# A change to a kernel

A Trainium2 kernel in Tile. Each change is traced through the code before it is run; then its result is given, and at the end why.

## The inputs

From the reference program:

~~~python
D_MODEL = 1024
BATCH = 1
SEQ = 256
DEPTH = 2
PLE_DIM = 256
D_FF = 2816
EPS = 1e-6
MLA_HEADS = 8
MLA_NOPE = 64
MLA_ROPE = 32
MLA_V = 64
MLA_Q_RANK = 384
MLA_KV_RANK = 256
ROPE_BASE = 10000.0
Q_BLOCK = 128
GLA_HEADS = 4
GLA_DK = 64
GLA_DV = 128
GLA_GATE_RANK = 16
GLA_TAU = 16.0
GLA_CHUNK = 64
RG_WIDTH = 512
RG_BLOCKS = 8
RG_CONV = 4
RG_C = 8.0
S5_GROUP = 16
S5_GROUPS = 32
S5_STATE = 64
S5_WIDTH = S5_GROUP * S5_GROUPS
EVEN_MIX_WIDTH = MLA_HEADS * MLA_V + GLA_HEADS * GLA_DV
ODD_MIX_WIDTH = RG_WIDTH + S5_WIDTH
EVEN_IN_SPLITS = [MLA_Q_RANK, MLA_KV_RANK, MLA_ROPE,
                  GLA_HEADS * GLA_DK, GLA_HEADS * GLA_DK, GLA_HEADS * GLA_DV,
                  GLA_GATE_RANK, GLA_HEADS * GLA_DV]
EVEN_IN_WIDTH = sum(EVEN_IN_SPLITS)
ODD_IN_SPLITS = [RG_WIDTH, RG_WIDTH, S5_WIDTH]
ODD_IN_WIDTH = sum(ODD_IN_SPLITS)
N_EVEN = (DEPTH + 1) // 2
N_ODD = DEPTH // 2
kernel_name = 'hybrid_mla_gla_rglru_s5_macaron'
_first_inputs = setup_inputs
~~~

The reference program's inputs, by name, type and shape:

~~~text
x: float32 [1, 256, 1024]
p: float32 [2, 1, 256, 256]
ffn_a_norm: float32 [2, 1024]
ffn_a_w1: float32 [2, 1024, 2816]
ffn_a_w3: float32 [2, 1024, 2816]
ffn_a_w2: float32 [2, 2816, 1024]
mix_norm: float32 [2, 1024]
ffn_b_norm: float32 [2, 1024]
ffn_b_w1: float32 [2, 1024, 2816]
ffn_b_w3: float32 [2, 1024, 2816]
ffn_b_w2: float32 [2, 2816, 1024]
ple_norm: float32 [2, 1024]
ple_w_gate: float32 [2, 1024, 1024]
ple_w_up: float32 [2, 256, 1024]
ev_w_in: float32 [1, 1024, 2224]
mla_q_norm: float32 [1, 384]
mla_w_q_up: float32 [1, 384, 768]
mla_kv_norm: float32 [1, 256]
mla_w_kv_up: float32 [1, 256, 1024]
gla_w_gate_up: float32 [1, 16, 256]
gla_b_gate: float32 [1, 256]
gla_out_norm: float32 [1, 128]
ev_w_out: float32 [1, 1024, 1024]
od_w_in: float32 [1, 1024, 1536]
rg_conv_w: float32 [1, 4, 512]
rg_conv_b: float32 [1, 512]
rg_w_a: float32 [1, 8, 64, 64]
rg_b_a: float32 [1, 512]
rg_w_i: float32 [1, 8, 64, 64]
rg_b_i: float32 [1, 512]
rg_lambda: float32 [1, 512]
s5_a_re: float32 [1, 32, 64]
s5_a_im: float32 [1, 32, 64]
s5_log_dt: float32 [1, 32]
s5_b_re: float32 [1, 32, 64, 16]
s5_b_im: float32 [1, 32, 64, 16]
s5_c_re: float32 [1, 32, 16, 64]
s5_c_im: float32 [1, 32, 16, 64]
s5_d: float32 [1, 32, 16]
s5_w_glu: float32 [1, 512, 512]
s5_b_glu: float32 [1, 512]
od_w_out: float32 [1, 1024, 1024]
final_norm: float32 [1024]
~~~

## The kernel

This version passes the check below. Parts that the changes do not touch are left out, as marked.

~~~python
import math
from contextlib import ExitStack
import numpy as np
import concourse.bass as bass
import concourse.tile as tile
from concourse import mybir
from concourse.masks import make_identity
from concourse._compat import with_exitstack
F32 = mybir.dt.float32
F32R = mybir.dt.float32r
BF16 = mybir.dt.bfloat16
I32 = mybir.dt.int32
AF = mybir.ActivationFunctionType
ALU = mybir.AluOpType
AX = mybir.AxisListType
P = 128
D = 1024
S = 256
KD = D // P
FF = 2816
NF = FF // P
PD = 256
EPS = 1e-6
DEPTH = 2
CH = 1024
W2_PARTS = ((0, 8), (8, 16), (16, 22))
NH, NOPE, ROPE, MV = 8, 64, 32, 64
GH, DK, DV, CK = 4, 64, 128, 64
ATT_SCALE = (NOPE + ROPE) ** -0.5
TAU = 16.0
RG_C = 8.0
NST = 16
MAGIC = 12582912.0
L4 = 4
NM = S // L4
STAGES = ["ffn_a0", "mix0", "ffn_b0", "ple0", "ffn_a1", "mix1", "ffn_b1", "ple1"]
def tiles_kxm(w, ms):
    K, M = w.shape
    return w.reshape(K // P, P, M // P, P).transpose(1, 2, 0, 3)[:, list(ms)]
def rows_kxm(w):
    return w.reshape(-1, P, w.shape[1]).transpose(1, 0, 2)
def state_tiles(a):
    t = a.reshape(4, 4, 2, 64, *a.shape[2:])
    t = np.moveaxis(t, (1, 0, 2, 3), (2, 3, 0, 1))
    return t.reshape(P, NST, *a.shape[2:])
CST = {}
M_SIDE = 1
F_SIDE = 16
ORDER = "r0 m0 s0 r1 m1 s1 o0 r2 m2 c0 o1 c1 r3 c2 c3 m3 b0 g0 b1 s2 b2 b3 s3 d g1 g2 g3 o2 e0 o3 y0 y2 e2 u0 h2 h0 f u1 z0 p0 p1 z2 p2 p3"
ODD_HALF = 0
RC_ENG = "vector"
EVEN_ORDER = "a x w0 w1 X Q0 d Q2 k Q4 Q6 K0 w2 V K2 e s0 q0 q1 l0 t0 w3 t1 l1 v0 t2 v1 t3 s4 v2 q2 o0 v3 o1 t4 q3 t5 t6 t7 v4 v5 u0 v6 v7 g y0 y2 u1 p0 p1 p2 p3"
UP1 = True
PLE_BUFS = 4
START_ENG = "PE", "Activation", "DVE"
WARM = 9
STATS = {0: range(KD)}
START = 3
CONST_GAP = 0
X_GAP = 192
G_GAP = {"mix0": 832, "ple0": 832, "mix1": 960, "ple1": 832}
W0B = 2
LAG = 3
PLE_DVE = 5
FIN0 = "vector"
LATE = 5, 8
EARLY = 3, 7
def pack(inp):
    w, names = [], []
    def put(a, name=None):
        w.append(np.ascontiguousarray(a).reshape(P, -1))
        names.append(name)
# ... lines 73 to 79 left out
    for st in STAGES:
# ... lines 81 to 98 left out
        elif i % 2 == 0:
# ... lines 100 to 107 left out
            for k in range(0, KD, 2):
                put(rows_kxm(gv)[:, k : k + 2], f"gv{k // 2}")
            qu = inp["mla_w_q_up"][0].reshape(384, NH, NOPE + ROPE)
            qu = np.concatenate([qu, qu[:, :, NOPE:][:, :, swap]], 2).reshape(384, NH * P)
            for h in range(0, NH, 2):
                put(tiles_kxm(qu, [h, h + 1]), f"qu{h}")
            kv = inp["mla_w_kv_up"][0].reshape(256, NH, NOPE + MV)
            put(tiles_kxm(kv[:, :, :NOPE].reshape(256, 512), range(4)), "ku")
            put(rows_kxm(kv[:, :, NOPE:].reshape(256, 512)), "vu")
            for k in range(0, KD, 2):
                put(rows_kxm(gr)[:, k : k + 2], f"gr{k // 2}")
            for m in range(KD):
                put(tiles_kxm(inp["ev_w_out"][0], [m]))
        else:
            win = inp["od_w_in"][0]
            for name, t in ((None, win[:, 1024:1536]), ("r", win[:, 512:1024]), ("g", win[:, :512])):
                for m in range(4):
                    put(tiles_kxm(t, [m]), name and f"{name}{m}")
            for m in range(0, 4, 2):
                put(tiles_kxm(inp["s5_w_glu"][0], [m, m + 1]), f"z{m}")
            for m in range(KD):
                put(tiles_kxm(inp["od_w_out"][0], [m]))
    sizes = {}
    off = n = 0
    for a, name in zip(w, names):
        sizes[n if name is None else name] = off, a.shape[1]
        off += a.size
        n += name is None
# ... lines 136 to 138 left out
    def col(name, a):
        nonlocal n
        CST[name] = n
        n += a.shape[1]
        cst.append(a)
# ... lines 144 to 155 left out
    col("s5_d", np.tile(inp["s5_d"][0].reshape(4, 4, 32).transpose(2, 1, 0).reshape(32, NST), (4, 1)))
# ... lines 157 to 180 left out
class Kernel:
    def __init__(self, ctx, tc, ins, out, sizes):
        self.tc, self.nc, self.ins, self.out = tc, tc.nc, ins, out
        pool = lambda name, bufs, **k: ctx.enter_context(tc.tile_pool(name=name, bufs=bufs, **k))
        self.cp = pool("const", 1)
        self.rawp = pool("raw", 5)
        self.wp = pool("wsplit", 5)
        self.xp = pool("x", 1)
        self.tp = pool("tmp", 2)
        self.ps = pool("ps", 1, space=bass.MemoryType.PSUM)
        self.sizes, self.wi, self.uid = sizes, 0, 0
        self.gap(self.cp, CONST_GAP)
        self.gap(self.xp, X_GAP)
    def name(self, s):
        self.uid += 1
        return f"{s}_{self.uid}"
    def t(self, pool, shape, tag, dt=F32, **k):
        return pool.tile(list(shape), dt, tag=tag, name=self.name(tag), **k)
    def gap(self, pool, n):
        if n:
            self.t(pool, [P, n // 4], "gap")
    def c(self, name, i=0, n=1):
        a = CST[name] + i
        return self.cst[:, a : a + n]
    def fetch(self, name=None, pool=None, parts=1):
# ... lines 206 to 210 left out
        raw = self.t(self.rawp, [P, CH], "raw")
        wh = self.t(pool or self.wp, [P, CH], "wh", F32R)
        wl = self.t(pool or self.wp, [P, CH], "wl", F32R)
        src = self.ins["w"][off : off + P * n].rearrange("(p n) -> p n", p=P)
        for i in range(parts):
            sl = slice(i * n // parts, (i + 1) * n // parts)
            nc.sync.dma_start(raw[:, sl], src[:, sl])
            yield
            nc.scalar.copy(wh[:, sl], raw[:, sl])
            self.last_split = nc.vector.tensor_sub(wl[:, sl], raw[:, sl], wh[:, sl].bitcast(F32))
            self.w = wh, wl
            yield
    def weights(self, name=None, pool=None, parts=1):
        for _ in self.fetch(name, pool, parts):
            pass
        return self.w
    def psum(self):
        return self.t(self.ps, [P, 512], "mm", bufs=5)
    def aux(self):
        return self.t(self.ps, [P, 512], "aux", bufs=3)
    def mm3(self, out, w, c, n, xh, xl, start, stop):
        mm = self.nc.tensor.matmul
        wh, wl = w[0][:, c : c + n], w[1][:, c : c + n]
        mm(out, wh, xh, start=start, stop=False)
        mm(out, wh, xl, start=False, stop=False)
        mm(out, wl, xh, start=False, stop=stop)
    def proj(self, out, w, c0, x, nk):
        for k in range(nk):
            self.mm3(out, w, c0 + k * P, P, x[0][:, k, :], x[1][:, k, :], k == 0, k == nk - 1)
    def first4(self, x, kn, kb):
        ws = [self.weights() for _ in range(4)]
        pts = [self.psum()[:, :S] for _ in range(4)]
        for k in range(KD):
            if k == kn:
                Rt = self.end_norm()
            if k == kb:
                R = self.spread(Rt)
            for j in range(4):
                self.mm3(pts[j], ws[j], k * P, P, x[0][:, k, :], x[1][:, k, :], k == 0, k == KD - 1)
        if kb == KD:
            R = self.spread(Rt)
        self.Rt = Rt
        return pts, R
    def split(self, hi, lo, src):
        self.nc.scalar.copy(hi, src)
        self.nc.vector.tensor_sub(lo, src, hi.bitcast(F32))
    def begin_norm(self, norm, buf):
        self.norm, self.acc = norm, None
        self.nx = self.xtiles(buf)
    def xtiles(self, buf):
        return [self.t(self.xp, [P, KD, S], f"x{part}{buf}", F32R) for part in "hl"]
    def h_done(self, m, eng=None):
        self.feed(m)
        self.stat(m, eng)
    def feed(self, m):
        nc, hm, g = self.nc, self.h[:, m, :], self.c(self.norm, m)
        xh, xl = self.nx[0][:, m, :], self.nx[1][:, m, :]
        nc.scalar.mul(xh, hm, g)
        nc.vector.scalar_tensor_tensor(out=xl, in0=hm, scalar=g, in1=xh.bitcast(F32), op0=ALU.mult, op1=ALU.subtract)
    def stat(self, m, eng=None, square=None):
        nc = self.nc
        eng = eng or nc.vector
        sq = self.t(self.tp, [P, S], "sq")
        if square is None:
            nc.scalar.activation(sq, self.h[:, m, :], AF.Square)
        else:
            square.tensor_mul(sq, self.h[:, m, :], self.h[:, m, :])
        if self.acc is None:
            self.acc = sq
        else:
            acc = self.t(self.tp, [P, S], "acc")
            eng.tensor_add(acc, self.acc, sq)
            self.acc = acc
    def rsqrt(self, eng, y, ms, t):
        eng.tensor_scalar(out=y.bitcast(I32), in0=ms.bitcast(I32), scalar1=-0.5, scalar2=float(0x5F3759DF - 2**30 - 2**22), op0=ALU.mult, op1=ALU.add)
        column = y.shape[1] == 1
        for _ in range(3):
            if column:
                eng.tensor_scalar(out=t, in0=y, scalar1=y, scalar2=ms, op0=ALU.mult, op1=ALU.mult)
                last = eng.tensor_scalar(out=y, in0=t, scalar1=1.5, scalar2=y, op0=ALU.add, op1=ALU.mult)
                continue
            eng.tensor_mul(t, y, y)
            eng.tensor_mul(t, t, ms)
            if eng is self.nc.vector:
                last = eng.scalar_tensor_tensor(out=y, in0=t, scalar=1.5, in1=y, op0=ALU.add, op1=ALU.mult)
            else:
                eng.tensor_scalar_add(t, t, 1.5)
                last = eng.tensor_mul(y, y, t)
        return last
    def end_norm(self):
        return self.root(self.summed())
    def summed(self):
        nc = self.nc
        pt = self.aux()
        for i in range(2):
            nc.tensor.matmul(pt[:, 2 * i : 2 * i + 2], self.acc[:, i * P : (i + 1) * P], self.ones[:, 0:2], start=True, stop=True)
        return pt
    def root(self, pt):
        nc = self.nc
        ms, t, Rt = (self.t(self.tp, [P, 2], n) for n in ("ms", "rt", "Rt"))
        nc.vector.tensor_scalar(out=ms, in0=pt[:, 0:4:2], scalar1=-0.5 / D, scalar2=-0.5 * EPS, op0=ALU.mult, op1=ALU.add)
        self.norm_end = self.rsqrt(nc.gpsimd, Rt, ms, t)
        return Rt
    def spread(self, Rt):
        pt = self.aux()[:, :S]
        for i in range(2):
            self.nc.tensor.transpose(pt[:, i * P : (i + 1) * P], Rt[:, i : i + 1].to_broadcast([P, P]), self.ident)
        R = self.t(self.tp, [P, S], "R")
        self.nc.scalar.copy(R, pt)
        return R
    def beside(self, side):
        ins = lambda i: getattr(i, "ins", i)
        with self.tc.issue_after(ins(self.last_split)), self.tc.issue_after(ins(self.norm_end)):
            next(side, None)
    def ffn(self, nxt, buf, side=iter(()), late=False):
        nc = self.nc
        x = self.nx
        with ExitStack() as ctx:
            gp = ctx.enter_context(self.tc.tile_pool(name=self.name("ffn"), bufs=1))
            self.gap(gp, G_GAP[nxt])
            gh, gl = (self.t(gp, [P, NF, S], n, F32R) for n in ("gh", "gl"))
            def epilogue(f, src):
                ab = self.t(gp, [P, 2, S], "ab", bufs=3)
                s = self.t(gp, [P, S], "s", bufs=3)
                if len(src) == 1:
                    nc.vector.tensor_mul(ab, src[0].rearrange("p (t s) -> p t s", t=2), R[:, None, :].to_broadcast([P, 2, S]))
                else:
                    for t in range(2):
                        nc.vector.tensor_mul(ab[:, t, :], src[t], R)
                nc.scalar.activation(s, ab[:, 0, :], AF.Silu)
                nc.vector.tensor_mul(s, s, ab[:, 1, :])
                self.split(gh[:, f, :], gl[:, f, :], s)
            if self.w0 is None:
                pts, R = self.first4(x, *(LATE if late else EARLY))
                epilogue(0, pts[:2])
                epilogue(1, pts[2:])
                first = 2
            else:
                pts = []
                for n in range(2 * LAG):
                    f, t = divmod(n, 2)
                    if t == 0:
                        pts.append(self.psum())
                    w = self.w0 if n == 0 else self.weights(parts=2 if n == 1 else 1)
                    if n == START + 1:
                        Rt = self.root(pt)
# ... lines 357 to 361 left out
                R = self.spread(Rt)
# ... lines 363 to 386 left out
    def ple_up(self, i, q):
# ... lines 388 to 391 left out
        for m in range(2):
            pt = self.psum()
            if f"ple{i}" == STAGES[-1]:
                for k in range(2):
                    t = slice(k * S + m * P, k * S + (m + 1) * P)
                    self.mm3(pt, (ph, pl), t.start, P, w[0][:, k * 512 : (k + 1) * 512], w[1][:, k * 512 : (k + 1) * 512], k == 0, k == 1)
                self.nc.scalar.copy(self.up[:, m, q * 512 : (q + 1) * 512], pt)
            else:
                for j in range(2):
                    for k in range(2):
                        self.mm3(pt[:, j * S : (j + 1) * S], w, ((2 * m + j) * 2 + k) * P, P,
                                 ph[:, k * S : (k + 1) * S], pl[:, k * S : (k + 1) * S], k == 0, k == 1)
                m4 = 4 * q + 2 * m
                self.nc.scalar.copy(self.up[:, m4 : m4 + 2, :], pt.rearrange("p (t s) -> p t s", t=2))
    def ple(self, nxt, buf):
        nc = self.nc
        up, x = self.up, self.nx
        def epilogue(m, src):
            z = self.t(self.tp, [P, S], "z", bufs=3)
            nc.vector.tensor_mul(z, src, R)
            nc.scalar.activation(z, z, AF.Sigmoid)
            eng = nc.vector if m >= PLE_DVE else nc.gpsimd
            eng.tensor_mul(z, z, up[:, m, :])
            hm = self.h[:, m, :]
            nc.vector.tensor_add(hm, hm, z)
            self.h_done(m, eng)
        with self.tc.tile_pool(name=self.name("ple"), bufs=PLE_BUFS) as pool:
            pts, R = self.first4(x, *EARLY)
# ... lines 420 to 422 left out
            for m in range(4, KD):
                pt = self.psum()[:, :S]
                self.proj(pt, self.weights(pool=pool if PLE_BUFS else None), 0, x, KD)
                epilogue(m, pt)
    def ple_last(self):
        nc, mm = self.nc, self.nc.tensor.matmul
        up, x = self.up, self.nx
        with self.tc.tile_pool(name="last", bufs=4) as pool:
# ... lines 431 to 434 left out
            def step(pt, i, k, w, c):
                a, b = (t[:, k, i * P : (i + 1) * P] for t in x)
                wh, wl = (t[:, c * S : (c + 1) * S] for t in w)
                mm(pt, a, wh, start=k == 0, stop=False)
                mm(pt, b, wh, start=False, stop=False)
                mm(pt, a, wl, start=False, stop=k == KD - 1)
            def turned(q, i):
                ht = self.aux()[:, :S]
                for j in range(2):
                    nc.tensor.transpose(ht[:, j * P : (j + 1) * P], self.h[:, 2 * q + j, i * P : (i + 1) * P], self.ident)
                return ht
            def epilogue(q, i, pt, ht):
                sl = slice(q * S, (q + 1) * S)
                z = self.t(pool, [P, S], "z")
                nc.scalar.activation(z, pt, AF.Sigmoid, scale=Rt[:, i : i + 1])
                nc.vector.tensor_mul(z, z, up[:, i, sl])
                nc.vector.tensor_add(z, z, ht)
                sq = self.t(self.tp, [P, S], "sq")
                nc.scalar.activation(sq, z, AF.Square, accum_out=sums[:, i, q : q + 1])
                nc.vector.tensor_mul(hg[:, i, sl], z, gain[:, sl])
            def finish(i):
                ms, y, t = (self.t(pool, [P, 1], n) for n in ("ms", "y", "t"))
                eng = nc.vector if i else getattr(nc, FIN0)
                nc.vector.reduce_sum(out=ms, in_=sums[:, i, :], axis=AX.X)
                eng.tensor_scalar(out=ms, in0=ms, scalar1=-0.5 / D, scalar2=-0.5 * EPS, op0=ALU.mult, op1=ALU.add)
                self.rsqrt(eng, y, ms, t)
                nc.scalar.mul(hg[:, i, 512:], hg[:, i, 512:], y)
                nc.vector.tensor_scalar_mul(hg[:, i, :512], hg[:, i, :512], y)
                for c in (512, 0):
                    nc.sync.dma_start(self.out[i * P : (i + 1) * P, c : c + 512], hg[:, i, c : c + 512])
# ... lines 465 to 485 left out
    def out_first(self, y, j, half):
        if j == 0:
            self.po, self.half = [], half
        w, pt = self.weights(), self.psum()[:, :S]
        self.po.append((w, pt))
        for k in range(4 * half, 4 * half + 4):
            self.mm3(pt, w, k * P, P, y[0][:, k, :], y[1][:, k, :], k == 4 * half, False)
    def out_proj(self, y, nxt, buf):
        self.begin_norm(nxt, buf)
        ks = [*range(4 * self.half, 4 * self.half + 4), *range(4 - 4 * self.half, 8 - 4 * self.half)]
        for m in range(KD):
            w, pt = self.po[m] if m < 4 else (self.weights(), self.psum()[:, :S])
            for n in range(4 if m < 4 else 0, KD):
                k = ks[n]
                self.mm3(pt, w, k * P, P, y[0][:, k, :], y[1][:, k, :], n == 0, n == KD - 1)
            hm = self.h[:, m, :]
            self.nc.vector.tensor_add(hm, hm, pt)
            self.h_done(m)
    def mix_even(self, nxt, buf):
        nc, ins = self.nc, self.ins
        x = self.nx
        mm = nc.tensor.matmul
        bc = lambda a, n: a[:, None, :].to_broadcast([a.shape[0], n, a.shape[1]])
        with ExitStack() as ctx:
            mp = ctx.enter_context(self.tc.tile_pool(name="even", bufs=1))
            T = lambda shape, tag, dt=F32, **k: self.t(mp, shape, tag, dt, **k)
# ... lines 512 to 537 left out
            for m in range(5):
# ... lines 539 to 541 left out
                if m in (0, 3):
                    sums.append(sq)
                else:
                    acc = T([P, S], {1: "ra", 2: "rb", 4: "kr"}[m])
                    nc.vector.tensor_add(acc, sums[-1], sq)
# ... lines 547 to 559 left out
            KK = T([P, 2, 4, 2, CK], "KK")
            KB, KC = T([P, 2, 2, CK], "KB"), T([P, 2, 2, CK], "wgate")
            qe = q0.rearrange("p a (c t) -> p a c t", t=CK)
            Q, K = T([P, NH, S], "Q"), T([P, NH, S], "K")
# ... lines 564 to 567 left out
            def linear_q(_):
                pt = self.psum().rearrange("p (t s) -> p t s", t=2)
                for j in range(2):
                    self.proj(pt[:, j, :], self.weights(f"gq{j}"), 0, x, KD)
                nc.vector.scalar_tensor_tensor(out=q0, in0=pt, scalar=DK**-0.5, in1=bc(R, 2), op0=ALU.mult, op1=ALU.mult)
            def linear_k(_):
                pt = self.psum().rearrange("p (t s) -> p t s", t=2)
                for j in range(2):
                    self.proj(pt[:, j, :], self.weights(f"gk{j}"), 0, x, KD)
                nc.vector.tensor_mul(k0, pt, bc(R, 2))
            def scale_columns(_):
                pst = self.aux()
                for j in range(2):
                    for i in range(2):
                        n = 2 * j + i
                        mm(pst[:, 2 * n : 2 * n + 2], sums[j][:, i * P : (i + 1) * P], self.ones[:, 0:2], start=True, stop=True)
                for j, n in enumerate((384, 256)):
                    nc.vector.tensor_scalar(out=mst[:, 2 * j : 2 * j + 2], in0=pst[:, 4 * j : 4 * j + 4 : 2], scalar1=-0.5 / n, scalar2=-0.5 * EPS, op0=ALU.mult, op1=ALU.add)
                self.rsqrt(nc.vector, Rc, mst, tst)
            def scale_rows(_):
                prc = self.aux()
                for n in range(4):
                    nc.tensor.transpose(prc[:, n * P : (n + 1) * P], Rc[:, n : n + 1].to_broadcast([P, P]), self.ident)
                nc.vector.tensor_mul(qtab, rope, prc[:, :S])
                nc.scalar.copy(Rkv, prc[:, S:])
            def decays(_):
                pz = self.aux().rearrange("p (t s) -> p t s", t=2)
                for p in range(2):
                    mm(pz[:, p, :], wgate[:, p * P : (p + 1) * P], mg[0:16, :], start=True, stop=True)
                for p in range(2):
                    nc.scalar.activation(ga[:, p, :], pz[:, p, :], AF.Abs, bias=self.c("b_gate", p))
# ... lines 599 to 611 left out
            def linear_prepared(_):
                eb, en, ee = pg["e"]
                v8 = lambda a: a.rearrange("p a (c t) -> p (a c) t", t=CK)
                nc.vector.tensor_mul(v8(q0), v8(q0), eb)
                kk8 = KK.rearrange("p a c e t -> p (a c) e t")
                nc.vector.tensor_mul(kk8[:, :, 0, :], v8(k0), en)
                nc.vector.tensor_mul(kk8[:, :, 1, :], v8(k0), ee)
                dec4 = dec.rearrange("p (a c) t -> p a c t", a=2)
                nc.vector.tensor_mul(KB[:, :, 0, :], KK[:, :, 0, 1, :], dec4[:, :, 1, :].to_broadcast([P, 2, CK]))
                nc.vector.tensor_copy(KB[:, :, 1, :], KK[:, :, 1, 1, :])
                nc.vector.tensor_mul(flat2(KC), flat2(KB), dec4[:, :, 2, :].to_broadcast([P, 2, 2 * CK]))
            def token_major(name, dst, fn, c):
# ... lines 624 to 626 left out
                for i in range(2):
                    for k in range(2 * c, 2 * c + 2):
                        a, b = (t[:, k, i * P : (i + 1) * P] for t in x)
                        wh, wl = (t[:, (k - 2 * c) * 512 : (k - 2 * c + 1) * 512] for t in w)
                        mm(pg[name][i], a, wh, start=k == 0, stop=False)
                        mm(pg[name][i], b, wh, start=False, stop=False)
                        mm(pg[name][i], a, wl, start=False, stop=k == KD - 1)
                    if c == 3:
                        nc.scalar.activation(dst[:, i, :], pg[name][i], fn, scale=Rt[:, i : i + 1])
            xq = (ch, cl)
            xkv = (ch[:, 3:, :], cl[:, 3:, :])
            def queries(h):
                w = self.weights(f"qu{h}")
                pq = self.psum().rearrange("p (t s) -> p t s", t=2)
                for j in range(2):
                    self.proj(pq[:, j, :], w, j * 3 * P, xq, 3)
                nc.vector.tensor_mul(Q[:, h : h + 2, :], pq, bc(qtab, 2))
            def keys(m):
                if m == 0:
# ... lines 646 to 650 left out
                    for r in (64, 96):
                        nc.gpsimd.tensor_copy(K[r : r + 32, :, :], kr[64:96, None, :].to_broadcast([32, NH, S]))
                pk = self.psum().rearrange("p (t s) -> p t s", t=2)
                for j in range(2):
                    self.proj(pk[:, j, :], pg["ku"], (m + j) * 2 * P, xkv, 2)
                for j in range(2):
                    r = slice(64 * j, 64 * j + 64)
                    nc.vector.tensor_mul(K[0:64, 2 * m + j : 2 * m + 4 : 2, :], pk[r], bc(Rkv[r], 2))
            def key_values(_):
                w = self.weights("vu")
                for i in range(2):
                    pv = self.psum()
                    for k in range(2):
                        a, b = (t[:, 3 + k, i * P : (i + 1) * P] for t in (ch, cl))
                        wh, wl = (t[:, k * 512 : (k + 1) * 512] for t in w)
                        mm(pv, a, wh, start=k == 0, stop=False)
                        mm(pv, b, wh, start=False, stop=False)
                        mm(pv, a, wl, start=False, stop=k == 1)
                    nc.scalar.mul(v[:, i, :], pv, Rc[:, 2 + i : 3 + i])
            mx, sm = T([P, 16], "mx"), T([P, 16], "sm")
            def softmax(ps, heads, a, n, c0):
                k = len(heads)
                sl = slice(c0, c0 + k)
                nc.vector.reduce_max(out=mx[:, sl], in_=ps, axis=AX.X)
                nc.vector.tensor_scalar_mul(mx[:, sl], mx[:, sl], -ATT_SCALE)
                for j, h in enumerate(heads):
                    nc.scalar.activation(prob[h][:, a : a + n], ps[:, j, :], AF.Exp, scale=ATT_SCALE, bias=mx[:, c0 + j : c0 + j + 1], accum_out=sm[:, c0 + j : c0 + j + 1])
                nc.vector.reciprocal(sm[:, sl], sm[:, sl])
                for j, h in enumerate(heads):
                    nc.vector.tensor_scalar_mul(prob[h][:, a : a + n], prob[h][:, a : a + n], sm[:, c0 + j : c0 + j + 1])
            y = self.xtiles("B")
            def scores(hq):
                pa = self.aux().rearrange("p (h k) -> p h k", h=4)
                for j in range(4):
                    mm(pa[:, j, :], Q[:, hq + j, :P], K[:, hq + j, :P], start=True, stop=False)
                    mm(pa[:, j, :], identb, maskb, start=False, stop=True)
                softmax(pa, range(hq, hq + 4), 0, P, hq)
                for hp in range(hq, hq + 4, 2):
                    pb = self.aux().rearrange("p (h k) -> p h k", h=2)
                    for j in range(2):
                        mm(pb[:, j, :], Q[:, hp + j, P:], K[:, hp + j, :], start=True, stop=False)
                        mm(pb[:, j, P:], identb, maskb, start=False, stop=True)
                    softmax(pb, range(hp, hp + 2), P, S, 8 + hp)
            pTs, pos = {}, {}
            def turned(h):
                pp = self.psum()[:, : 3 * P]
                for i in range(3):
                    nc.tensor.transpose(pp[:, i * P : (i + 1) * P], prob[h][:, i * P : (i + 1) * P], self.ident)
                pTs[h] = T([P, 3 * P], "pT", bufs=2)
                if h % 2:
                    nc.vector.tensor_copy(pTs[h], pp)
                else:
                    nc.scalar.copy(pTs[h], pp)
            def values(h):
                m = h // 4
                if h % 4 == 0:
                    pos[m] = self.psum().rearrange("p (t s) -> p t s", t=2)
                r = 64 * (h % 2)
                dst = pos[m][r : r + 64, h // 2 % 2, :]
                mm(dst, v[:, 0, h * MV : (h + 1) * MV], pTs[h][:, :S], start=True, stop=False)
                mm(dst[:, P:], v[:, 1, h * MV : (h + 1) * MV], pTs[h][:, S:], start=False, stop=True)
                if h % 4 == 3:
                    self.split(y[0][:, 2 * m : 2 * m + 2, :], y[1][:, 2 * m : 2 * m + 2, :], pos[m])
            prob = {h: T([P, 3 * P], f"prob{h}") for h in range(NH)}
            kp = keep.bitcast(I32)
            def linear_scores(a):
                r = slice(64 * a, 64 * a + 64)
                p0 = self.aux().rearrange("p (h s) -> p h s", h=2)
                p1 = self.aux()[:, :S].rearrange("p (h s) -> p h s", h=2)
                for p in range(2):
                    q = lambda c: qe[r, p, c, :]
                    kk = KK.rearrange("p a c e t -> p a (c e t)")[r, p]
                    mm(p0[0:64, p, 0:64], kk[:, 0:64], q(0), start=True, stop=True)
                    mm(p0[:, p, 64:128], kk[:, 64:192], q(1), start=True, stop=True)
                    mm(p0[:, p, 128:192], flat2(KB)[r, p], q(2), start=True, stop=True)
                    mm(p0[:, p, 192:256], flat2(KC)[r, p], q(3), start=True, stop=True)
                    mm(p1[0:64, p, 0:64], kk[:, 256:320], q(2), start=True, stop=True)
                    mm(p1[:, p, 64:128], kk[:, 320:448], q(3), start=True, stop=True)
                for ps, c0 in ((p0, 0), (p1, S)):
                    nc.vector.copy_predicated(att[0:64, a::2, c0 : c0 + 64], kp[0:64, :, 0:64], ps[0:64, :, 0:64])
                    nc.vector.copy_predicated(att[:, a::2, c0 + 64 : c0 + P], kp[:, :, 64:128], ps[:, :, 64:128])
                nc.scalar.copy(att[:, a::2, P:S], p0[:, :, P:S])
            heads = lambda a: a.rearrange("p (h e) -> p h e", h=GH)
            ms, mt, rs = T([P, 8], "oms"), T([P, 8], "omt"), T([P, 8], "ors")
            yb = T([P, 2, GH, DV], "ch")
            def linear_out(i):
                po = self.aux().rearrange("p (h e) -> p h e", h=GH)
                for h in range(GH):
                    cols = slice(h * DV, (h + 1) * DV)
                    mm(po[:, h, :], att[:, h, i * P : (i + 1) * P], gv[:, 0, cols], start=True, stop=i == 0)
                    if i:
                        mm(po[:, h, :], att[:, h, S:], gv[:, 1, cols], start=False, stop=True)
                sq = T([P, GH, DV], "ga")
                nc.scalar.activation(sq, po, AF.Square)
                sl = slice(i * GH, (i + 1) * GH)
                nc.vector.reduce_sum(out=ms[:, sl], in_=sq, axis=AX.X)
                nc.vector.tensor_scalar(out=ms[:, sl], in0=ms[:, sl], scalar1=-0.5 / DV, scalar2=-0.5 * EPS, op0=ALU.mult, op1=ALU.add)
# ... lines 748 to 751 left out
            def linear_y(h):
                py = self.aux().rearrange("p (t s) -> p t s", t=2)
                for j in range(2):
                    for i in range(2):
                        nc.tensor.transpose(py[:, j, i * P : (i + 1) * P], yb[:, i, h + j, :], self.ident)
                self.split(y[0][:, 4 + h : 6 + h, :], y[1][:, 4 + h : 6 + h, :], py)
            def gate(_):
                for i in range(2):
                    nc.vector.tensor_mul(yb[:, i], yb[:, i], heads(gg[:, i, :]))
# ... lines 761 to 768 left out
            for st in EVEN_ORDER.split():
                steps[st[0]](int(st[1:] or 0))
            self.out_proj(y, nxt, buf)
            order.__exit__(None, None, None)
# ... lines 773 to 790 left out
    def s5_prep(self, pool, xbuf):
        nc, ins = self.nc, self.ins
        self.s5p = pool
        V = nc.vector
        N = lambda tag: self.t(pool, [P, NST], tag)
# ... lines 796 to 813 left out
        V.tensor_scalar(out=s, in0=z, scalar1=-1.9515295891e-4, scalar2=8.3321608736e-3, op0=ALU.mult, op1=ALU.add)
        mul(s, s, z)
        V.scalar_tensor_tensor(out=s, in0=s, scalar=-1.6666654611e-1, in1=z, op0=ALU.add, op1=ALU.mult)
        V.scalar_tensor_tensor(out=s, in0=s, scalar=1.0, in1=r, op0=ALU.bypass, op1=ALU.mult)
        add(s, s, r)
        yield
        V.tensor_scalar(out=c, in0=z, scalar1=2.443315711809948e-5, scalar2=-1.388731625493765e-3, op0=ALU.mult, op1=ALU.add)
        mul(c, c, z)
        V.scalar_tensor_tensor(out=c, in0=c, scalar=4.166664568298827e-2, in1=z, op0=ALU.add, op1=ALU.mult)
        V.scalar_tensor_tensor(out=c, in0=c, scalar=-0.5, in1=z, op0=ALU.add, op1=ALU.mult)
        V.tensor_scalar_add(c, c, 1.0)
        V.tensor_scalar(out=t, in0=k, scalar1=0.25, scalar2=-0.375, op0=ALU.mult, op1=ALU.add)
# ... lines 826 to 828 left out
        V.scalar_tensor_tensor(out=k, in0=t, scalar=-4.0, in1=k, op0=ALU.mult, op1=ALU.add)
        V.tensor_scalar(out=hs, in0=k, scalar1=1.5, scalar2=None, op0=ALU.is_ge)
        V.scalar_tensor_tensor(out=k, in0=hs, scalar=-2.0, in1=k, op0=ALU.mult, op1=ALU.add)
        V.tensor_scalar(out=hs, in0=hs, scalar1=-2.0, scalar2=1.0, op0=ALU.mult, op1=ALU.add)
        yield
        V.tensor_scalar(out=t, in0=k, scalar1=-1.0, scalar2=1.0, op0=ALU.mult, op1=ALU.add)
# ... lines 835 to 853 left out
        V.tensor_scalar_add(nr, are, -1.0)
        mul(fr, nr, lr)
        mul(t, aim, li)
        yield
        add(fr, fr, t)
        mul(fr, fr, den)
        mul(fi, aim, lr)
        mul(t, nr, li)
        sub(fi, fi, t)
        mul(fi, fi, den)
        yield
        m4 = N("m4")
        mul(m4, mag, mag)
        mul(m4, m4, m4)
        b = lambda a, n: a[:, :, None].to_broadcast([P, NST, n])
        G = 16
        tmp, tmp2 = (self.t(pool, [P, NST * 32], f"ct{i}") for i in range(2))
        def cmul(ore, oim, xre, xim, yre, yim, n, conj=False):
            shp = lambda a: a[:, : NST * n].rearrange("p (a b) -> p a b", a=NST)
            u, w = shp(tmp), shp(tmp2)
            mul(u, xre, yre)
            mul(w, xim, yim)
            yield
            (add if conj else sub)(ore, u, w)
            mul(u, xim, yre)
            yield
            mul(w, xre, yim)
            (sub if conj else add)(oim, u, w)
            yield
        two = lambda tag: self.t(pool, [P, 2, NST, G], tag)
        pair = lambda a: [a[:, i] for i in range(2)]
        def put(dst, src):
            for half in range(2):
                r, g = slice(64 * half, 64 * half + 64), slice(16 * half, 16 * half + 16)
                nc.scalar.copy(dst[r, :, g], src[r])
        BB = [self.t(self.xp, [P, NST, L4, 32], f"x{part}{xbuf}") for part in "hl"]
        CX = self.t(pool, [P, 2, NST, L4 + 1, 32], "cx")
        for a in (*BB, CX):
            nc.gpsimd.memset(a, 0.0)
        raw = two("s0")
        nc.sync.dma_start(raw, ins["sb"])
        cur = two("s1")
        yield from cmul(*pair(cur), *pair(raw), b(fr, G), b(fi, G), G)
        for j in (3, 2, 1, 0):
            for i in range(2):
                put(BB[i][:, :, j, :], cur[:, i])
            if j:
                prev, cur = cur, two("s" + str((j + 1) % 2))
                yield from cmul(*pair(cur), *pair(prev), b(are, G), b(aim, G), G)
        cur = two("s1")
        nc.sync.dma_start(cur, ins["sc"])
        V.tensor_scalar_mul(cur[:, 1], cur[:, 1], -1.0)
        yield
        for j in range(L4 + 1):
            for i in range(2):
                put(CX[:, i, :, j, :], cur[:, i])
            if j < L4:
                prev, cur = cur, two("s" + str(j % 2))
                yield from cmul(*pair(cur), *pair(prev), b(are, G), b(aim, G), G, conj=True)
        rot = self.t(pool, [P, 2, NST, NM], "rot")
        V.memset(rot[:, 0, :, 0:1], 1.0)
        V.memset(rot[:, 1, :, 0:1], 0.0)
        a, e = [ec, es], [N("e0"), N("e1"), N("e2"), N("e3")]
        def square(o, x):
            mul(o[0], x[0], x[0])
            mul(o[1], x[1], x[1])
            sub(o[0], o[0], o[1])
            V.scalar_tensor_tensor(out=o[1], in0=x[0], scalar=2.0, in1=x[1], op0=ALU.mult, op1=ALU.mult)
        square(e[:2], a)
        square(e[2:], e[:2])
        cur, other = e[2:], e[:2]
        n = 1
        while n < NM:
            yield from cmul(rot[:, 0, :, n : 2 * n], rot[:, 1, :, n : 2 * n], rot[:, 0, :, :n], rot[:, 1, :, :n], b(cur[0], n), b(cur[1], n), n)
            n *= 2
            if n < NM:
                square(other, cur)
                cur, other = other, cur
        self.s5 = BB, CX, rot, m4
        lam = self.c("rg_lambda", 0, 4)
        e0, e1, z, z2, cf = (self.t(pool, [P, 4], f"sp{n}") for n in range(5))
        V.tensor_scalar_mul(e0, lam, -1.0)
        yield
        V.tensor_tensor(out=e1, in0=lam, in1=e0, op=ALU.min)
        e = self.exp_small(pool, e1, "spe")
        yield
        V.tensor_scalar_add(z2, e, 2.0)
        V.reciprocal(z2, z2)
        V.tensor_mul(z, e, z2)
        V.tensor_mul(z2, z, z)
        V.tensor_scalar_mul(cf, z2, 1.0 / 19.0)
        yield
        for n in (17, 15, 13, 11, 9, 7, 5, 3):
            V.scalar_tensor_tensor(out=cf, in0=cf, scalar=1.0 / n, in1=z2, op0=ALU.add, op1=ALU.mult)
        V.scalar_tensor_tensor(out=cf, in0=cf, scalar=1.0, in1=z, op0=ALU.add, op1=ALU.mult)
        V.tensor_scalar_max(e0, e0, 0.0)
        V.scalar_tensor_tensor(out=cf, in0=cf, scalar=2.0, in1=e0, op0=ALU.mult, op1=ALU.add)
        V.tensor_scalar_mul(e1, cf, RG_C)
        V.tensor_scalar_mul(cf, cf, -RG_C)
        self.decay = cf, e1
    def mix_odd(self, nxt, buf):
        nc, ins = self.nc, self.ins
        x = self.nx
        mm, V = nc.tensor.matmul, nc.vector
        BB, CX, rot, m4 = self.s5
        bc = lambda a, n: a[:, None, :].to_broadcast([a.shape[0], n, a.shape[1]])
        f2 = lambda a: a.rearrange("p a b -> p (a b)")
        with ExitStack() as ctx:
            mp = ctx.enter_context(self.tc.tile_pool(name="odd", bufs=1))
            T = lambda shape, tag, dt=F32, **k: self.t(mp, shape, tag, dt, **k)
            bd = T([P, 2, 4, P], "bd")
            nc.sync.dma_start(bd, ins["bd"])
            KT = [T([P, 4, L4, 32], f"KT{i}") for i in range(2)]
            for a in KT:
                nc.gpsimd.memset(a, 0.0)
            one0 = T([P, 4, NM], "one0")
            nc.gpsimd.memset(one0, 1.0)
            nc.gpsimd.memset(one0[:, :, 0:1], 0.0)
            xr = T([P, 4, 3 + S], "xr")
            nc.gpsimd.memset(xr[:, :, 0:3], 0.0)
            BT = {}
            def s5_mats(b):
                kt = KT[b % 2]
                BT[b] = T([P, 2, 4, P], "BT", bufs=2)
                for i in range(2):
                    pt = self.aux()
                    for t in range(4):
                        nc.tensor.transpose(pt[:, t * P : (t + 1) * P], f2(BB[i][:, 4 * b + t]), self.ident)
                    nc.scalar.copy(f2(BT[b][:, i]), pt)
                pk = self.aux()[0:32].rearrange("p (t j c) -> p t j c", t=4, j=L4)
                dm = T([32, 4, 32], "dm")
                nc.gpsimd.tensor_mul(dm, self.ident[0:32, None, 0:32].to_broadcast([32, 4, 32]), self.c("s5_d", 4 * b, 4)[0:32, :, None].to_broadcast([32, 4, 32]))
                for t in range(4):
                    for i in range(2):
                        mm(pk[:, t], BB[i][:, 4 * b + t, 3, :], CX[:, i, 4 * b + t, 0:L4, :], start=i == 0, stop=False)
                    mm(pk[:, t, 0, :], self.ident[0:32, 0:32], dm[:, t, :], start=False, stop=True)
                for j in range(L4):
                    r = slice(32 * j, 32 * j + 32)
                    eng = V.tensor_copy if j % 2 else nc.scalar.copy
                    eng(kt[r, :, j:, :], pk[:, :, : L4 - j, :])
            XS = {}
            def s5_states(b):
                sl = slice(4 * b, 4 * b + 4)
                pw = self.aux().rearrange("p (t i m) -> p t i m", t=4, i=2)
                for t in range(4):
                    for i in range(2):
                        mm(pw[:, t, i, :], BT[b][:, i, t, :], u4[:, b, t, :], start=True, stop=True)
                cs, sn = (rot[:, i, sl, None, :].to_broadcast([P, 4, 2, NM]) for i in range(2))
                t1, t2 = (self.t(self.s5p, [P, 4, 2, NM], f"ct{i}") for i in range(2))
                V.tensor_mul(t1, pw, cs)
                V.tensor_mul(t2, pw, sn)
                W = self.t(self.s5p, [P, 2, 4, NM], f"s{b % 2}")
                V.tensor_add(W[:, 0], t1[:, :, 0, :], t2[:, :, 1, :])
                V.tensor_sub(W[:, 1], t1[:, :, 1, :], t2[:, :, 0, :])
                dmg = T([P, 4, NM], "dmg")
                nc.gpsimd.tensor_mul(dmg, one0, m4[:, sl, None].to_broadcast([P, 4, NM]))
                for i in range(2):
                    V.tensor_tensor_scan(out=f2(W[:, i]), data0=f2(dmg), data1=f2(W[:, i]), initial=0.0, op0=ALU.mult, op1=ALU.add)
                xs = XS[b] = T([P, 2, 4, NM], "XS", bufs=2)
                nc.gpsimd.memset(xs[:, :, :, 0:1], 0.0)
                cs, sn = (rot[:, i, None, sl, : NM - 1].to_broadcast([P, 2, 4, NM - 1]) for i in range(2))
                u1, u2 = (self.t(self.s5p, [P, 2, 4, NM], f"ct{i}") for i in range(2))
                V.tensor_mul(u1[:, :, :, : NM - 1], W[:, :, :, : NM - 1], cs)
                V.tensor_mul(u2[:, :, :, : NM - 1], W[:, :, :, : NM - 1], sn)
                V.tensor_sub(xs[:, 0, :, 1:], u1[:, 0, :, : NM - 1], u2[:, 1, :, : NM - 1])
                V.tensor_add(xs[:, 1, :, 1:], u2[:, 0, :, : NM - 1], u1[:, 1, :, : NM - 1])
            def s5_out(b):
                kt = KT[b % 2]
                py = self.aux()[:, :S].rearrange("p (t m) -> p t m", t=4)
                for t in range(4):
                    for i in range(2):
                        mm(py[:, t, :], f2(CX[:, i, 4 * b + t, 1:, :]), XS[b][:, i, t, :], start=i == 0, stop=False)
                    mm(py[:, t, :], f2(kt[:, t]), u4[:, b, t, :], start=False, stop=True)
                for j in range(L4):
                    nc.scalar.activation(yg[32 * b : 32 * b + 32, :, j * NM : (j + 1) * NM], py[32 * j : 32 * j + 32], AF.Gelu_apprx_tanh)
            order = self.tc.manual_schedule(engines={mybir.EngineType.PE})
            order.__enter__()
            pts, R = self.first4(x, *EARLY)
            us = T([P, 4, L4, NM], "us")
            for t in range(4):
                V.tensor_mul(us[:, t].rearrange("p j m -> p m j"), pts[t].rearrange("p (m j) -> p m j", j=L4), R.rearrange("p (m j) -> p m j", j=L4))
            u4 = T([P, 4, 4, NM], "u4")
            for b in range(4):
                for j in range(L4):
                    eng = nc.scalar.copy if (b + j) % 2 else V.tensor_copy
                    eng(u4[32 * j : 32 * j + 32, b, :, :], us[32 * b : 32 * b + 32, :, j, :])
            yg = T([P, 4, S], "us")
            def projected(dst, name, t):
                pt = self.psum()[:, :S]
                self.proj(pt, self.weights(f"{name}{t}"), 0, x, KD)
                V.tensor_mul(dst, pt, R)
            xc, ri, xg = (T([P, 4, S], n) for n in ("xc", "ri", "xg"))
            def conv(t):
                tap = lambda j: self.c("conv_w", 4 * j + t)
                nc.scalar.activation(xc[:, t, :], xr[:, t, 3:], AF.Identity, scale=tap(3), bias=self.c("rg_conv_b", t))
                for j in range(3):
                    V.scalar_tensor_tensor(out=xc[:, t, :], in0=xr[:, t, j : j + S], scalar=tap(j), in1=xc[:, t, :], op0=ALU.mult, op1=ALU.add)
            rg = {}
            def gates(t):
                if t == 0:
                    rg["a"] = T([P, 4, S], "av")
                av = rg["a"]
                pt = self.aux().rearrange("p (t s) -> p t s", t=2)
                for a in range(2):
                    mm(pt[:, a, :], bd[:, a, t, :], xc[:, t, :], start=True, stop=True)
                nc.scalar.activation(av[:, t, :], pt[:, 0, :], AF.Sigmoid, bias=self.c("rg_b_a", t))
                nc.scalar.activation(ri[:, t, :], pt[:, 1, :], AF.Sigmoid, bias=self.c("rg_b_i", t))
            def decayed(_):
                av, om = rg["a"], T([P, 4, S], "bd")
                cf, e1 = self.decay
                for t in range(4):
                    nc.scalar.activation(om[:, t, :], av[:, t, :], AF.Tanh, scale=e1[:, t : t + 1])
                V.tensor_mul(f2(ri), f2(ri), f2(xc))
                for t in range(4):
                    nc.scalar.activation(av[:, t, :], av[:, t, :], AF.Exp, scale=cf[:, t : t + 1])
                nc.scalar.activation(xc, av, AF.Square)
                V.scalar_tensor_tensor(out=f2(om), in0=f2(xc), scalar=1.0, in1=f2(om), op0=ALU.add, op1=ALU.mult)
                nc.scalar.activation(om, om, AF.Sqrt)
                V.tensor_mul(f2(ri), f2(ri), f2(om))
                nc.gpsimd.memset(av[:, :, 0:1], 0.0)
                V.tensor_tensor_scan(out=f2(ri), data0=f2(av), data1=f2(ri), initial=0.0, op0=ALU.mult, op1=ALU.add)
            def gelu(t):
                sl = slice(t, t + 2)
                nc.scalar.activation(xg[:, sl], xg[:, sl], AF.Gelu_apprx_tanh)
            def gated(t):
                sl = slice(t, t + 2)
                V.tensor_mul(f2(xg[:, sl]), f2(xg[:, sl]), f2(ri[:, sl]))
            gin = [T([P, 4, S], "BT", F32R, bufs=2) for _ in range(2)]
            def half_gin(t):
                sl = slice(t, t + 2)
                self.split(gin[0][:, sl], gin[1][:, sl], yg[:, sl])
            def glu(m):
                w = self.weights(f"z{m}")
                pt = self.psum().rearrange("p (t s) -> p t s", t=2)
                for j in range(2):
                    self.proj(pt[:, j, :], w, j * 4 * P, gin, 4)
                steps_of = lambda a: a.rearrange("p (j m) -> p j m", j=L4)
                for j in range(2):
                    sg = self.t(self.tp, [P, S], "sq")
                    nc.scalar.activation(sg, pt[:, j, :], AF.Sigmoid, bias=self.c("s5_b_glu", m + j))
                    yt = self.t(self.tp, [P, S], "z", bufs=3)
                    V.tensor_mul(yt.rearrange("p (m j) -> p j m", j=L4), steps_of(sg), steps_of(yg[:, m + j, :]))
                    self.split(y[0][:, 4 + m + j, :], y[1][:, 4 + m + j, :], yt)
            y = self.xtiles("B")
# ... lines 1098 to 1108 left out
            for st in ORDER.split():
                steps[st[0]](int(st[1:] or 0))
            self.out_proj(y, nxt, buf)
            order.__exit__(None, None, None)
    def open_up(self, ctx, i):
        pool = ctx.enter_context(self.tc.tile_pool(name=self.name("up"), bufs=1, side="right"))
        self.up = self.t(pool, [P, 2, D] if "ple%d" % i == STAGES[-1] else [P, KD, S], "up")
    def run(self):
        nc, ins = self.nc, self.ins
# ... lines 1118 to 1122 left out
        nc.scalar.activation(warm, self.ones[:, 0:2], AF.Silu)
        pt = self.aux()
        for _ in range(WARM):
            nc.tensor.matmul(pt[:, :P], self.ones, self.ones, start=True, stop=True)
        self.ident = self.t(self.cp, [P, P], "ident")
        make_identity(nc, self.ident)
        self.h = self.t(self.cp, [P, KD, S], "h")
        kind = STAGES[0][:3]
        def load(m):
            nc.sync.dma_start(self.h[:, m : m + 2, :], ins["xT"][:, m : m + 2, :])
        self.begin_norm(STAGES[0], "B" if STAGES[0] == "mix1" else "A")
        self.w0 = None
        if kind == "ffn":
# ... lines 1136 to 1150 left out
            self.w0 = self.w
        else:
            for m in range(0, KD, 2):
                load(m)
            for m in range(KD):
                self.h_done(m)
        s5, ctx, prep, up = None, ExitStack(), iter(()), None
        for n, st in enumerate(STAGES):
            nxt = STAGES[n + 1] if n + 1 < len(STAGES) else "final"
            kind, i = st[:-1], int(st[-1])
            if kind.startswith("ffn"):
                if nxt == "mix1":
                    s5 = ctx.enter_context(self.tc.tile_pool(name="s5", bufs=1))
                    prep = self.s5_prep(s5, "A")
                self.ffn(nxt, "B" if nxt == "mix1" else "A", prep, n > 0 and STAGES[n - 1][:3] == "ple")
            elif kind == "ple":
                if up is None:
# ... lines 1168 to 1171 left out
                if nxt == "final":
                    self.ple_last()
                else:
                    self.ple(nxt, "B")
                up.close()
# ... lines 1177 to 1181 left out
            else:
                if s5 is None:
                    s5 = ctx.enter_context(self.tc.tile_pool(name="s5", bufs=1))
# ... lines 1185 to 1192 left out
def flat2(a):
    return a.rearrange("p a b c -> p a (b c)")
@with_exitstack
def emit(ctx, tc, ins, out, sizes):
    Kernel(ctx, tc, ins, out, sizes).run()
def kernel(**inputs):
    import concourse.bacc as _bacc
    from concourse.bass_utils import run_bass_kernel_spmd as _run
    nc = _bacc.Bacc("TRN2", target_bir_lowering=False, num_devices=1)
    packed, sizes = pack({k: np.asarray(v) for k, v in inputs.items()})
    arrays, ins = {}, {}
    for name, a in packed.items():
        a = np.ascontiguousarray(a)
        arrays[f"in_{name}_dram"] = a
        ins[name] = nc.dram_tensor(f"in_{name}_dram", a.shape, mybir.dt.from_np(a.dtype), kind="ExternalInput").ap()
    out = nc.dram_tensor("out_0_dram", (S, D), F32, kind="ExternalOutput").ap()
# ... lines 1209 to 1213 left out
~~~

## The check

Each version is built for the chip and then run in the instruction-level simulator with its race detector on. The run must end, and the outputs must be finite and agree with the reference within bounds. A version can fail by a data race, a semaphore race, a deadlock, NaN or inf, wrong values, a read of memory that it has not written, or a refusal by the build. The simulator fills memory that was never written with NaN and refuses most reads of bytes that still belong to an earlier tile. Tile gives a tile its slot at its first write; tiles of one tag take their slots in the order in which the code first writes them, while other ready work may be reordered; a deadlock over slots is found when the kernel is built. The race detector takes semaphore waits and drains, with what follows from them, as order. Queue order serves between TensorE's matmuls and transposes, except in the row-tile case below; on another engine it does not order a compute instruction's write after an earlier compute instruction's read, whatever the distance. It also counts as data races, when nothing orders them, two engines on one PSUM bank and 32-partition quadrant, reads included; two matmuls from different row tiles of one tiling mode into one bank and quadrant; and two Pool instructions in which different Q7 cores both read or both write the same 16 partitions, the cores being counted from each operand's start partition. A wait on an engine's compute instruction covers its earlier compute instructions. Most reads of SBUF or PSUM bytes last written under another tensor's name are refused, padding included.

## Change 1, to the kernel above

~~~diff
--- before.py
+++ after.py
@@ -896,7 +896,7 @@
         yield from cmul(*pair(cur), *pair(raw), b(fr, G), b(fi, G), G)
         for j in (3, 2, 1, 0):
             for i in range(2):
-                put(BB[i][:, :, j, :], cur[:, i])
+                put(BB[i][:, :, L4 - 1 - j, :], cur[:, i])
             if j:
                 prev, cur = cur, two("s" + str((j + 1) % 2))
                 yield from cmul(*pair(cur), *pair(prev), b(are, G), b(aim, G), G)
@@ -980,17 +980,18 @@
                     for t in range(4):
                         nc.tensor.transpose(pt[:, t * P : (t + 1) * P], f2(BB[i][:, 4 * b + t]), self.ident)
                     nc.scalar.copy(f2(BT[b][:, i]), pt)
-                pk = self.aux()[0:32].rearrange("p (t j c) -> p t j c", t=4, j=L4)
+                pk = self.aux()[:, :P].rearrange("p (t c) -> p t c", t=4)
                 dm = T([32, 4, 32], "dm")
                 nc.gpsimd.tensor_mul(dm, self.ident[0:32, None, 0:32].to_broadcast([32, 4, 32]), self.c("s5_d", 4 * b, 4)[0:32, :, None].to_broadcast([32, 4, 32]))
                 for t in range(4):
                     for i in range(2):
-                        mm(pk[:, t], BB[i][:, 4 * b + t, 3, :], CX[:, i, 4 * b + t, 0:L4, :], start=i == 0, stop=False)
-                    mm(pk[:, t, 0, :], self.ident[0:32, 0:32], dm[:, t, :], start=False, stop=True)
+                        mm(pk[:, t], f2(BB[i][:, 4 * b + t]), CX[:, i, 4 * b + t, 0, :], start=i == 0, stop=i == 1)
+                V.tensor_add(pk[0:32], pk[0:32], dm)
                 for j in range(L4):
-                    r = slice(32 * j, 32 * j + 32)
-                    eng = V.tensor_copy if j % 2 else nc.scalar.copy
-                    eng(kt[r, :, j:, :], pk[:, :, : L4 - j, :])
+                    lo = 32 * (L4 - 1 - j)
+                    for a, n in ((0, 32), (32, 32), (64, 32)) if lo == 32 else ((0, P - lo),):
+                        eng = V.tensor_copy if a == 32 or j == 3 else nc.scalar.copy
+                        eng(kt[lo + a : lo + a + n, :, j, :], pk[a : a + n])
             XS = {}
             def s5_states(b):
                 sl = slice(4 * b, 4 * b + 4)
@@ -1036,7 +1037,7 @@
             for b in range(4):
                 for j in range(L4):
                     eng = nc.scalar.copy if (b + j) % 2 else V.tensor_copy
-                    eng(u4[32 * j : 32 * j + 32, b, :, :], us[32 * b : 32 * b + 32, :, j, :])
+                    eng(u4[P - 32 - 32 * j : P - 32 * j, b, :, :], us[32 * b : 32 * b + 32, :, j, :])
             yg = T([P, 4, S], "us")
             def projected(dst, name, t):
                 pt = self.psum()[:, :S]
~~~

### Trace

1. The diff, hunk by hunk.
 - `s5_prep`: the destination of `put` in `BB[i]` moves from slot j to slot `L4 - 1 - j`. Tags and shape are unchanged.
 - `s5_mats`, head: `pk` becomes an `aux` view [128, 4, 32] (512 bytes per partition, one bank) instead of [32, 4, 4, 32].
 - `s5_mats`, matmuls: the stationary operand is all of `f2(BB[i][:, 4 * b + t])`, the moving operand is CX power 0, and the identity matmul with `dm` is gone.
 - `s5_mats`, new `V.tensor_add(pk[0:32], pk[0:32], dm)` in PSUM.
 - `s5_mats`, copies: partition blocks of `pk` go to `kt[..., j, :]`, split in three when `lo == 32`.
 - `mix_odd`: `u4` is written at partitions `P - 32 - 32 * j`.

2. BB. `cur` starts as the scaled B at j=3 and is multiplied by A on each later trip. Trip j=3 now writes slot 0 with B; j=2 writes slot 1 with AB; j=0 writes slot 3 with A^3 B. So slot d holds A^d B. The four slots are still each written once after `nc.gpsimd.memset(a, 0.0)`, so no slot lacks data.

3. u4. Trip j=0 writes partitions 96 to 127, j=1 64 to 95, j=3 0 to 31. All 128 rows are written for each b, and slot s holds time 3-s. Does the state product still pair power with time? `mm(pw[:, t, i, :], BT[b][:, i, t, :], u4[:, b, t, :], ...)` contracts over rows. BT is the transpose of `f2(BB...)`, so row block s holds A^s B and meets time 3-s. The chunk state is the sum of A^(3-time) B u, as before. This closes.

4. pk. Shapes: stationary [128 states, 128], moving [128, 32], output `pk[:, t]` [128, 32]. `f2` in this scope flattens "p a b", and `BB[i][:, 4b+t]` is [P, 4, 32], giving [P, 128]. Both operands are F32 tiles, as in the earlier matmul. Row 32d+cin, column cout holds the sum over i of (A^d B)_i times CX_i at power 0. `V.tensor_scalar_mul(cur[:, 1], cur[:, 1], -1.0)` negates the imaginary part of C first, so the sum is Re(A^d B C). The old form put the power on CX with `conj=True`, which gives conj(C A^d) and the same real number. This agrees up to fp32 rounding.

5. Accumulation groups. t=0: i=0 with start, i=1 with stop. t=1 then issues a start in the same bank. Does that harm t=0? The Trainium skill's PSUM page says that `first_mm` clears bits over the bank but not data, and group 0 has no further matmul. t=3 ends likewise. Every matmul now has K=128, so no row tiles differ here. All 128 columns of all 128 rows are written before any read.

6. The D term. `dm` is [32, 4, 32], diagonal in cin and cout, and belongs to delay 0. Delay 0 is d=0, rows 0 to 31, which is `pk[0:32]`. The shapes match. Is the operand form legal? There is one PSUM tensor input, one SBUF input and an fp32 output in PSUM; the PSUM page allows a VectorE write of 4-byte dtypes and at most one tensor input from PSUM. No matmul accumulates onto `pk` after the add, so stale or set bits do not enter. The writer of `dm` is the unchanged Pool multiply; Tile makes the add wait for it. The next b's `dm`, a single slot, waits for this add, which waits on nothing later in Pool.

7. kt copies by hand. Output time j, slot s (time 3-s) and delay d satisfy s = 3-j+d.
 - j=0: lo=96, `((0, 32),)`, ScalarE, rows 0 to 31 of pk to kt rows 96 to 127: delay 0, correct.
 - j=1: lo=64, (0, 64), ScalarE, kt rows 64 to 127: slot 2 gets K0, slot 3 gets K1, correct.
 - j=2: lo=32, three copies to rows 32, 64 and 96 with K0, K1, K2; the middle one is on VectorE.
 - j=3: lo=0, (0, 128), VectorE, all rows: K0 to K3.
 The conditional expression parses as two alternatives of a tuple of pairs. The names `a`, `n` and `lo` are local to `s5_mats`, and nothing earlier in it uses them.

8. Partition ranges. Starts are 0, 32, 64 and 96. A block from 32 is 32 rows, a block from 64 is at most 64 rows, a block from 96 is 32. The one awkward span, 96 rows from 32, is what the split avoids. The `u4` writes are 32 rows at quadrant starts. No range crosses partition 128.

9. Zero part of kt. Unwritten blocks are s < 3-j, the inputs later than the output. `KT[i]` is cleared once by Pool, and every b writes the same set of blocks, so those zeros survive reuse for b+2. The contraction `mm(py[:, t, :], f2(kt[:, t]), u4[:, b, t, :], ...)` now reads slots in the same reversed order as u4. Columns of `kt` remain (jout, cout), so `py[32 * j : 32 * j + 32]` is still output time j. It pairs with CX power j+1 unchanged.

10. Ordering on pk. Can ScalarE read pk while VectorE adds or reads? The add writes rows 0 to 31; ScalarE's j=0, j=1 and first j=2 copies overlap it and wait. The ScalarE copy of rows 64 to 95 against the VectorE read of all rows at j=3 is a read against a read on one bank, which the PSUM page counts as a collision. Tile's bank tracker serializes any same-bank pair of two engines within a tensor, and all these accesses are of one `aux` tile. VectorE's own read after its add overlaps rows only at j=3; it is a tracked dependency and gets its wait. The next holder of the aux slot waits on the release, which depends on all accessors.

11. Reuse of KT and deadlock. ORDER has `m0 … m1 … o0 … m2` and `o1 … m3`, so each KT is rewritten after its reader was issued, with Tile adding the write-after-read wait. PE is held in program order. Removing the identity matmul takes away a PE wait on `dm`; the new VectorE wait depends on PE matmuls issued earlier and on Pool work that needs no later step. Each `s5_mats` still takes three aux slots in the same order, each first written by PE. No cycle appears.

12. The left-out lines of `mix_odd` are between the output tile `y` and the loop over ORDER; the printed users of BB, KT and u4 are all covered above.

13. Weighing: layout reversal is consistent in BB, BT, u4 and kt, and no fault was met. The riskiest new access is the in-place VectorE add in PSUM with copies on two engines after it. It is closed by the one-PSUM-input fp32 form and by Tile's same-bank serialization within the tile. The forecast is a pass.

Verdict before the run: it passes the check (chance of passing: 90 in 100).

### Result

The version passed the check. It also gave the right result on a Trainium2 chip.

## Why change 1 passed

A near version was refused by the build:

~~~text
AssertionError: TensorCopy input 0 (aux_1368_9346) accesses 64 partitions starting at partition 32; an SBUF/PSUM operand of a non-DMA instruction must start at partition 0 (up to 128 partitions), 64 (up to 64) or 32 or 96 (up to 32)
  line 1198, in emit: Kernel(ctx, tc, ins, out, sizes).run()
  line 1192, in run: self.mix_odd(nxt, "A")
  line 1111, in mix_odd: steps[st[0]](int(st[1:] or 0))
  line 994, in s5_mats: eng(kt[lo + a : lo + a + n, :, j, :], pk[a : a + n])
~~~

From that version to this one:

~~~diff
--- before.py
+++ after.py
@@ -990,6 +990,6 @@
                 for j in range(L4):
                     lo = 32 * (L4 - 1 - j)
-                    for a, n in ((0, 64), (64, 64)) if lo == 0 else ((0, 32), (32, 64)) if lo == 32 else ((0, 128 - lo),):
-                        eng = V.tensor_copy if (a + j) % 2 else nc.scalar.copy
+                    for a, n in ((0, 32), (32, 32), (64, 32)) if lo == 32 else ((0, P - lo),):
+                        eng = V.tensor_copy if a == 32 or j == 3 else nc.scalar.copy
                         eng(kt[lo + a : lo + a + n, :, j, :], pk[a : a + n])
             XS = {}
~~~

The change holds because reversing the slot order is done in all four places together. `BB[i][:, :, L4 - 1 - j, :]` puts A^s B in slot s, `u4[P - 32 - 32 * j : P - 32 * j, ...]` puts time 3-s there, BT follows BB by transpose, and the `kt` copies start at `lo = 32 * (L4 - 1 - j)`. The one full-width product then yields every delay's kernel with CX at power 0.

The easiest place to break was the copy at j=2, where `lo == 32` and 96 rows of `kt` from partition 32 must be filled from `pk[0:96]`. The line `((0, 32), (32, 32), (64, 32)) if lo == 32` keeps each operand within the start rule that the message states: start 0 up to 128, 64 up to 64, 32 or 96 up to 32.

The near version used `((0, 32), (32, 64))` there. Its second pair reads `pk[32:96]`, which is the 64 partitions starting at 32 that the message names as input 0. The passing version cuts that block into two of 32. The output of that pair, at `kt` rows 64 to 127, was itself legal; the input alone was refused.

The trace in hindsight. The forecast was right. Step 8 decided the build question: it listed the starts and named the 96 rows from 32 as the span that the split avoids. It checked block lengths without stating the rule for a start at 32, and did not separate input from output; the message supplies both. Recounted: j=0 gives `lo` 96 and 32 rows, j=1 gives 64 and 64, j=2 three blocks of 32, j=3 all 128; step 7's placement agrees. In step 10 the claim "VectorE's own read after its add overlaps rows only at j=3" is right, since its j=2 copy reads rows 32 to 63 and the add writes 0 to 31. The result settles the doubts over the in-place PSUM add and the two-engine reads of `pk`.

To carry over. When a change moves partition blocks between offsets, check input and output of each copy separately against the start rule: a block starting at partition 32 or 96 may cover at most 32 partitions, one at 64 at most 64.
